# A change to a kernel

A Trainium2 kernel in Tile. Each change is traced through the code before it is run; then its result is given, and at the end why.

## The inputs

From the reference program:

~~~python
D_MODEL = 2048
BATCH = 1
SEQ = 1024
DEPTH = 1
D_MIX = D_MODEL
SB_HEADS = 8
SB_HEAD_DIM = 128
SB_WIDTH = SB_HEADS * SB_HEAD_DIM
DF_HEADS = 8
DF_QK_DIM = 64
DF_V_DIM = 2 * DF_QK_DIM
DF_WIDTH = DF_HEADS * DF_V_DIM
ROPE_DIM = DF_QK_DIM // 4
ROPE_THETA = 500000.0
PLE_DIM = 256
Q_BLOCK = 128
NORM_EPS = 1e-6
SUBLN_EPS = 1e-5
LAMBDA_STD = 0.1
IN_SIZES = (SB_WIDTH, SB_WIDTH, SB_WIDTH, SB_WIDTH,
            DF_HEADS * 2 * DF_QK_DIM, DF_HEADS * 2 * DF_QK_DIM,
            DF_WIDTH, DF_WIDTH)
IN_COLS = sum(IN_SIZES)
kernel_name = "hybrid_stickbreak_diffattn_ple"
_drawn_inputs = setup_inputs
def setup_inputs(seed: int = 0) -> dict:
    key = jax.random.key(seed)
    ks = jax.random.split(key, 16)
    f32 = jnp.float32
    nrm = lambda k, shape, scale: jax.random.normal(k, shape, f32) * scale
    return {
        "x": nrm(ks[0], (BATCH, SEQ, D_MODEL), 1.0),
        "p": nrm(ks[1], (DEPTH, BATCH, SEQ, PLE_DIM), 1.0),
        "norm_mix_g": 1.0 + nrm(ks[2], (DEPTH, D_MODEL), 0.02),
        "w_in": nrm(ks[3], (DEPTH, D_MODEL, IN_COLS), D_MODEL ** -0.5),
        "lambda_q1": nrm(ks[4], (DEPTH, DF_QK_DIM), LAMBDA_STD),
        "lambda_k1": nrm(ks[5], (DEPTH, DF_QK_DIM), LAMBDA_STD),
        "lambda_q2": nrm(ks[6], (DEPTH, DF_QK_DIM), LAMBDA_STD),
        "lambda_k2": nrm(ks[7], (DEPTH, DF_QK_DIM), LAMBDA_STD),
        "subln_g": 1.0 + nrm(ks[8], (DEPTH, DF_V_DIM), 0.02),
        "w_out": nrm(ks[9], (DEPTH, D_MIX, D_MODEL), D_MIX ** -0.5),
        "norm_ple_g": 1.0 + nrm(ks[10], (DEPTH, D_MODEL), 0.02),
        "w_ple_gate": nrm(ks[11], (DEPTH, D_MODEL, D_MODEL), D_MODEL ** -0.5),
        "w_ple_proj": nrm(ks[12], (DEPTH, PLE_DIM, D_MODEL), PLE_DIM ** -0.5),
        "norm_final_g": 1.0 + nrm(ks[13], (D_MODEL,), 0.02),
    }
def setup_inputs(seed=0):
    import zlib
    import numpy as np
    out = dict(_drawn_inputs(seed))
    spreads = {}
    factors = {'norm_mix_g': 3.93,
     'lambda_k1': 6.312,
     'lambda_q2': 6.707,
     'subln_g': 69.371,
     'norm_ple_g': 200.0,
     'norm_final_g': 21.283,
     'p': 3.172,
     'w_ple_gate': 4.517,
     'w_ple_proj': 3.175}
    for name, (base, spread) in spreads.items():
        noise = np.random.default_rng([zlib.crc32(name.encode()), seed]).standard_normal(out[name].shape)
        drawn = base * np.exp(spread * noise) if base else spread * noise
        out[name] = __import__('jax').numpy.asarray(drawn.astype(out[name].dtype))
    for name, factor in factors.items():
        out[name] = (out[name] * factor).astype(out[name].dtype)
    return out
~~~

## The kernel

This version passes the check below. Parts that the changes do not touch are left out, as marked.

~~~python
import math
from collections import deque
from contextlib import ExitStack
from functools import partial
import numpy as np
import concourse.bass as bass
import concourse.tile as tile
from concourse import mybir
from concourse import bacc as _bacc
from concourse.bass_utils import run_bass_kernel_spmd
F32 = mybir.dt.float32
F32R = mybir.dt.float32r
BF16 = mybir.dt.bfloat16
AF = mybir.ActivationFunctionType
ALU = mybir.AluOpType
AX = mybir.AxisListType
P = 128
D = 2048
S = 1024
HALF = 512
NK = D // P
H = 8
SB_SCALE = 128.0 ** -0.5
DF_SCALE = 64.0 ** -0.5
ORDER1 = [*range(16)]
ORDER0 = [*range(8, 16), *range(8)]
EPS = 1e-6
SUB_EPS = 1e-5
GAPS, GAPD = 5, 6
LATS = 12, 14
LATD = 11, 20
NORM_LAT = 11
LAM0 = 0.8 - 0.6 * math.exp(0.0)
NEG = -1.0e30
def build(nc, tc, ap):
    with ExitStack() as ctx:
        _body(ctx, nc, tc, ap)
def _body(ctx, nc, tc, ap):
    PSUM = bass.MemoryType.PSUM
    const = ctx.enter_context(tc.tile_pool(name="const", bufs=1))
    xp = ctx.enter_context(tc.tile_pool(name="xp", bufs=1))
    wp = ctx.enter_context(tc.tile_pool(name="wp", bufs=2))
    ev = ctx.enter_context(tc.tile_pool(name="ev", bufs=1))
    pp = ctx.enter_context(tc.tile_pool(name="pp", bufs=2, space=PSUM))
    dram = ctx.enter_context(tc.tile_pool(name="dram", bufs=1, space=bass.MemoryType.DRAM))
    V, G, A, T = nc.vector, nc.gpsimd, nc.scalar, nc.tensor
    gvec = const.tile([P, 3, NK], F32, name="gvec", tag="gvec")
    nc.sync.dma_start(gvec, ap["gvec"])
    ident = const.tile([P, P], F32, name="ident", tag="ident")
    masks = const.tile([P, 2, P], BF16, name="masks", tag="masks")
    subg = const.tile([P, 1], F32, name="subg", tag="subg")
    lamv = ev.tile([P, 4, 64], F32, name="lamv", tag="sm", bufs=5)
    onesr = const.tile([P, P], F32R, name="onesr", tag="onesr")
    ones = onesr.bitcast(F32)
    G.memset(ones, 1.0 / P)
    eps6 = const.tile([P, 1], F32, name="eps6", tag="eps6")
    G.memset(eps6, EPS)
    eps5 = const.tile([P, 1], F32, name="eps5", tag="eps5")
    G.memset(eps5, SUB_EPS)
    lsum = const.tile([P, 2], F32, name="lsum", tag="lsum")
    lam = const.tile([P, 1], F32, name="lam", tag="lam")
    qzs = [const.tile([P, 2, HALF], F32R, name=f"qz{i}", tag=f"qz{i}") for i in range(2)]
    nqz = [0]
    def consts_late():
        V.tensor_scalar(subg, subg, 1.0 - LAM0, None, op0=ALU.mult)
        V.tensor_tensor(lamv[:, 0::2, :], lamv[:, 0::2, :], lamv[:, 1::2, :], op=ALU.mult)
        V.reduce_sum(lsum, lamv[:, 0::2, :], axis=AX.X)
        A.activation(lsum, lsum, AF.Exp)
        V.tensor_tensor(lam, lsum[:, 0:1], lsum[:, 1:2], op=ALU.subtract)
        V.tensor_scalar(lam, lam, LAM0, None, op0=ALU.add)
    lastadd, lastx, lastw, lastsig = [None], [None], [None], [None]
    def rstd_from(ms, scale, eps_t, eps, out, t):
        A.activation(out, ms, AF.Ln, bias=eps_t[:, 0:1], scale=scale)
        A.activation(out, out, AF.Exp, scale=-0.5)
        V.scalar_tensor_tensor(t, ms, eps / scale, out, op0=ALU.add, op1=ALU.mult)
        V.scalar_tensor_tensor(t, t, -0.5 * scale, out, op0=ALU.mult, op1=ALU.mult)
        V.scalar_tensor_tensor(out, t, 1.5, out, op0=ALU.add, op1=ALU.mult)
    class SumSq:
        def __init__(self, pool, tag):
            self.acc = pool.tile([P, HALF], F32, name="ssq", tag=tag, bufs=1)
            self.first = True
            self.tail = []
        def add(self, t, eng=G):
            if self.first:
                A.activation(self.acc, t, AF.Square)
                self.first = False
            else:
                s = ev.tile([P, HALF], F32, name="sq", tag="sq", bufs=2)
                A.activation(s, t, AF.Square)
                lastadd[0] = eng.tensor_tensor(self.acc, self.acc, s, op=ALU.add)
        def add_last(self, ts):
            for t in ts:
                s = ev.tile([P, HALF], F32, name="sq", tag="sq", bufs=2)
                A.activation(s, t, AF.Square)
                self.tail.append(s)
        def rstd(self, pool, tag):
            ps = pp.tile([P, HALF], F32, name="ssps", tag="t")
            n = len(self.tail)
            T.matmul(ps, ones, self.acc, start=True, stop=n == 0)
            for i, s in enumerate(self.tail):
                T.matmul(ps, ones, s, start=False, stop=i == n - 1)
            out = pool.tile([P, HALF], F32, name="rstd", tag=tag, bufs=1)
            rstd_from(ps, 1.0 / NK, eps6, EPS, out, self.acc)
            return out
    def split_scaled(kt, src, gcol):
        h = xp.tile([P, HALF], F32R, name=f"xh{kt}", tag=f"xh{kt}")
        l = xp.tile([P, HALF], F32R, name=f"xl{kt}", tag=f"xl{kt}")
        if gcol is None:
            lastx[0] = A.copy(h, src)
            V.tensor_tensor(l, src, h.bitcast(F32), op=ALU.subtract)
        else:
            lastx[0] = A.activation(h, src, AF.Copy, scale=gcol)
            V.scalar_tensor_tensor(l, src, gcol, h.bitcast(F32), op0=ALU.mult, op1=ALU.subtract)
        return h, l
    KT = [2 * pc + k2 + 8 * kh for pc in range(4) for k2 in range(2) for kh in range(2)]
    def wprep(wsrc, pc, by_halves=False):
        raw = wp.tile([P, 2, 2, 2, P], F32, name="wraw", tag="wraw", bufs=2)
        hi = wp.tile([P, 2, 2, 2, P], F32R, name="whi", tag="whi")
        lo = wp.tile([P, 2, 2, 2, P], F32R, name="wlo", tag="wlo")
        def part(o):
            lastw[0] = nc.sync.dma_start(raw[:, o], wsrc[pc][:, o])
            A.copy(hi[:, o], raw[:, o])
            V.tensor_tensor(lo[:, o], raw[:, o], hi[:, o].bitcast(F32), op=ALU.subtract)
        part(slice(0, 1 if by_halves else 2))
        return hi, lo, partial(part, slice(1, 2))
    class Stream:
        def __init__(self):
            units = [ap["w_in"][hd][i] for order in (ORDER1, ORDER0) for hd in order for i in range(2)]
            units += [ap[n][u] for n in ("w_out", "w_gate") for _ in range(2) for u in range(8)]
            self.todo = deque((w, pc) for w in units[:-1] for pc in range(4))
            self.ready = deque()
        def prep(self, by_halves=False):
            hi, lo, second = wprep(*self.todo.popleft(), by_halves=by_halves)
            self.ready.append((hi, lo))
            return second
        def take(self):
            if not self.ready:
                self.prep()
            r = self.ready.popleft()
            if self.todo and len(self.ready) < 1:
                self.prep()
            return r
    class Side:
        def __init__(self):
            self.q = []
            self.now = 0
        def add(self, steps):
            self.q = sorted(self.q + [(self.now + t, fn) for t, fn in steps], key=lambda e: e[0])
        def tick(self):
            self.now += 1
            while self.q and self.q[0][0] < self.now:
                self.q.pop(0)[1]()
    stream = Stream()
    side = Side()
    def unit(X, acc=None):
        if acc is None:
            acc = [pp.tile([P, HALF], F32, name=f"acc{c}", tag="acc", bufs=2) for c in range(2)]
        for pc in range(4):
            hi, lo = stream.take()
            for c in range(2):
                for j in range(4):
                    k2, kh = j // 2, j % 2
                    xh, xl = X[pc * 2 + k2 + 8 * kh]
                    first = pc == 0 and j == 0
                    last = pc == 3 and j == 3
                    T.matmul(acc[c], hi[:, k2, kh, c, :], xh, start=first, stop=False)
                    T.matmul(acc[c], hi[:, k2, kh, c, :], xl, start=False, stop=False)
                    T.matmul(acc[c], lo[:, k2, kh, c, :], xh, start=False, stop=last)
                    side.tick()
        return acc
    mixed_d = dram.tile([2, NK, P, HALF], F32, name="mixed_d", tag="mixed_d")
    k_d = dram.tile([2 * H, P, 2 * HALF], F32R, name="k_d", tag="k_d")
    kl_d = dram.tile([H, P, HALF], F32R, name="kl_d", tag="kl_d")
    v_d = dram.tile([2 * H, P, 2 * HALF], F32R, name="v_d", tag="v_d")
    def attention(at, pz, half, hd, q, qz, K, KL, VV, sg, vf):
        sb = hd < H
        nkey = HALF * len(K)
        nb = nkey // P
        ws = {}
# ... lines 180 to 183 left out
        def scores(c, rb):
            z = pz.tile([P, S], F32, name="z", tag="z")
            rs = slice(rb * P, rb * P + P)
            for ki, k in enumerate(K):
                c0 = min(rb * P, HALF - 256) if ki == 0 else 0
                o = z[:, ki * HALF + c0:(ki + 1) * HALF]
                side_by_side = ki == 0 and rb == 3
                if side_by_side and sb:
                    for i in range(2):
# ... lines 193 to 203 left out
            if rb == 3:
                zm = ev.tile([P, P], F32, name="zm", tag="zm", bufs=1)
# ... lines 206 to 209 left out
        def weights(rb, c):
# ... lines 211 to 213 left out
            if sb:
                pt = at.tile([P, S], F32, name="pt", tag="pt")
                bt = at.tile([P, S], F32, name="bt", tag="bt", bufs=3)
                st = at.tile([P, S], F32, name="st", tag="st")
# ... lines 218 to 223 left out
            mx = at.tile([P, 1], F32, name="mx", tag="mx", bufs=8)
            V.reduce_max(mx, z[:, vw], axis=AX.X, negate=True)
            et = at.tile([P, S], F32, name="et", tag="pt" if c else "bt", bufs=2 if c else 3)
            l = at.tile([P, 1], F32, name="l", tag="l", bufs=8)
# ... lines 228 to 237 left out
        def values():
            vps = pp.tile([P, 4, P], F32, name="vps", tag="t")
            for j in range(4):
                T.transpose(vps[:, j, :], vf[:, j * P:(j + 1) * P], ident)
            v = at.tile([P, 2, 4, P], F32R, name="v", tag="v")
            A.copy(v[:, 0], vps)
            V.tensor_tensor(v[:, 1], vps, v[:, 0].bitcast(F32), op=ALU.subtract)
            if half == 1:
                G.dma_start(v_d[hd], v.rearrange("p a b c -> p (a b c)"))
            VV.insert(0, v)
        def turn(pr, g):
            g0 = 2 * (pr + g)
            tp = pp.tile([P, 2, 2 * P], F32, name="tp", tag="t")
# ... lines 251 to 255 left out
            wh = at.tile([P, 2, 2 * P], F32R, name="awh", tag="awh")
            wl = at.tile([P, 2, 2 * P], F32R, name="awl", tag="awl")
            if g == 0:
                lead = at.tile([P, 2, P], F32R, name="lead", tag="lead")
# ... lines 260 to 268 left out
        def mix(pr, g):
            if g == 0:
                avs[pr] = pp.tile([P, 4, P], F32, name="av", tag="t")
# ... lines 272 to 288 left out
            sm = ev.tile([P, 2, P], F32, name="sm", tag="sm", bufs=5)
# ... lines 290 to 297 left out
            sq = ev.tile([P, 2 * P], F32, name="sqv", tag="sm", bufs=5)
            A.activation(sq, av, AF.Square)
            V.scalar_tensor_tensor(sg[:, ms_], av, subg[:, 0:1], sg[:, ms_], op0=ALU.mult, op1=ALU.mult)
            sqh = ev.tile([P, 2 * P], F32R, name="sqh", tag="sm", bufs=5)
            sql = ev.tile([P, 2 * P], F32R, name="sql", tag="sm", bufs=5)
# ... lines 303 to 305 left out
        def norm(pr):
            ms_ = slice(pr * 2 * P, (pr + 1) * 2 * P)
            sq, sqh, sql = sqs[pr]
            msq = pp.tile([P, 2 * P], F32, name="msq", tag="t")
            T.matmul(msq, onesr, sqh, start=True, stop=False)
            T.matmul(msq, onesr, sql, start=False, stop=True)
            rs_ = ev.tile([P, 2 * P], F32, name="rsub", tag="sm", bufs=5)
            rstd_from(msq, 1.0, eps5, SUB_EPS, rs_, sq)
            V.tensor_tensor(sg[:, ms_], sg[:, ms_], rs_, op=ALU.mult)
            if pr == 1:
                nc.sync.dma_start(mixed_d[half, hd], sg)
# ... lines 317 to 323 left out
        last = t0 + gap * (n0 - 1)
# ... lines 325 to 337 left out
    with tc.tile_pool(name="at", bufs=2) as at, tc.tile_pool(name="pz", bufs=2, space=PSUM) as pz:
        SWAP = [i + 8 if i < 8 else i - 8 if i < 16 else i for i in range(32)]
        rstds = {}
        man = tc.manual_schedule(engines={T.engine})
        man.__enter__()
        for half in (1, 0):
            tsl = slice(half * HALF, half * HALF + HALF)
            X = {}
            if half == 1:
# ... lines 347 to 349 left out
                for i in range(8):
# ... lines 351 to 353 left out
                    x2 = at.tile([P, 2, HALF], F32, name="x2", tag=("bt", "pt", "k2", "v2")[i % 4], bufs=(3, 2, 2, 2)[i % 4])
                    src = ap["xT"].rearrange("(a k p) t -> k p a t", a=2, p=P)[kts[0], :, :, tsl]
                    if i == 0:
                        for j in range(2):
                            nc.sync.dma_start(x2[:, j, :], src[:, j, :])
                        rest_of_w()
                    elif i < 4:
                        nc.sync.dma_start(x2, src)
                    else:
                        with tc.issue_after(lastw[0].ins):
                            nc.sync.dma_start(x2, src)
                    for j in range(2):
                        kt = kts[j]
                        X[kt] = split_scaled(kt, x2[:, j, :], gvec[:, 0, kt:kt + 1])
                        xs.append(x2[:, j, :])
            else:
                for kt in KT:
                    xt = ev.tile([P, HALF], F32, name="xt", tag="xt", bufs=2)
                    nc.sync.dma_start(xt, ap["xT"][kt * P:(kt + 1) * P, tsl])
                    X[kt] = split_scaled(kt, xt, gvec[:, 0, kt:kt + 1])
            cs = at.tile([P, 2, HALF], F32, name="cs", tag="cs", bufs=1)
            if half == 0:
                G.dma_start(cs, ap["rope"][:, :, tsl])
            for hd in (ORDER0, ORDER1)[half]:
                sb = hd < H
                def f32t(nm):
                    return ev.tile([P, HALF], F32, name=nm, tag="f", bufs=4)
                if half == 1 and hd == H + 1:
                    with tc.issue_after(lastsig[0].ins):
                        A.preload_act_table_set("natural_log_exp_and_others")
                acc = unit(X)
                if half == 1 and hd == 0:
                    pinx = lastx[0]
# ... lines 387 to 404 left out
                    za = pz.tile([P, 2, HALF], F32, name="za", tag="z")
                    acc2 = unit(X, acc=[za[:, 0, :], za[:, 1, :]])
                rstd = rstds[half]
                q = at.tile([P, 2, HALF], F32R, name="q", tag="q")
                k = at.tile([P, 2, HALF + P], F32R, name="k", tag="k")
# ... lines 410 to 415 left out
                KL = None if sb else at.tile([P, 2, HALF], F32R, name="kl", tag="st")
# ... lines 417 to 451 left out
                sg = at.tile([P, HALF], F32, name="sg", tag="sg", bufs=3)
# ... lines 453 to 459 left out
                K = [k]
                VV = []
                if half == 1:
                    G.dma_start(k_d[hd].rearrange("p (a b) -> p a b", a=2), k[:, :, 0:HALF])
                    if not sb:
                        G.dma_start(kl_d[hd - H], KL[:, 0, :])
                else:
                    k2 = at.tile([P, 2, HALF], F32R, name="k2", tag="k2")
                    G.dma_start(k2.rearrange("p a b -> p (a b)"), k_d[hd])
                    if not sb:
                        G.dma_start(KL[:, 1, :], kl_d[hd - H])
                    v2 = at.tile([P, 2, 4, P], F32R, name="v2", tag="v2")
                    G.dma_start(v2.rearrange("p a b c -> p (a b c)"), v_d[hd])
                    K.append(k2)
                    VV.append(v2)
                side.add(attention(at, pz, half, hd, q, qz, K, KL, VV, sg, vf))
                if half == 1 and hd == H:
                    pin = lastw[0].ins
                    ss0 = SumSq(ev, "ssq")
                    for kt in range(NK):
                        xt = ev.tile([P, HALF], F32, name="xs", tag="xt", bufs=2)
                        with tc.issue_after(pin):
                            nc.sync.dma_start(xt, ap["xT"][kt * P:(kt + 1) * P, 0:HALF])
                        ss0.add(xt)
                if half == 1 and hd == H + 2:
                    rstds[0] = ss0.rstd(ev, "rstd0")
        h = {}
        hpair = {}
        ss = {}
        rst = {}
        H1 = (None, None, "k2", "v2", "q", "k", "v", "cs")
        H0 = ("k2", "v2", "q", "bt", "bt", "bt", "pt", "pt")
        BUFS = {"cs": 1, "bt": 3}
        def pair(nm, tag, dt=F32, shape=(P, 2, HALF)):
            return at.tile(list(shape), dt, name=nm, tag=tag, bufs=BUFS.get(tag, 2))
        def rows2(nm, u):
            return ap[nm].rearrange("(a k p) t -> k p a t", a=2, p=P)[u]
        def gained(half, ch):
            A.activation(h[half, ch], h[half, ch], AF.Copy, scale=gvec[:, 2, ch:ch + 1])
        def final(half, ts, r, us, eng=V):
            o = slice(half * HALF + ts.start, half * HALF + ts.stop)
            for u in us:
                hp = hpair.get((half, u))
                if half == 0 and u == 7:
                    for c in range(2):
                        t = h[half, u + 8 * c][:, ts]
                        V.scalar_tensor_tensor(t, t, gvec[:, 2, u + 8 * c:u + 8 * c + 1], r, op0=ALU.mult, op1=ALU.mult)
                elif hp is not None:
                    t = hp[:, :, ts]
                    eng.tensor_tensor(t, t, r.unsqueeze(1).to_broadcast([P, 2, ts.stop - ts.start]), op=ALU.mult)
                else:
                    for c in range(2):
                        t = h[half, u + 8 * c][:, ts]
                        eng.tensor_tensor(t, t, r, op=ALU.mult)
                        nc.sync.dma_start(ap["out"][(u + 8 * c) * P:(u + 8 * c + 1) * P, o], t)
                if hp is not None:
                    nc.sync.dma_start(rows2("out", u)[:, :, o], hp[:, :, ts])
        for half in (1, 0):
            tsl = slice(half * HALF, half * HALF + HALF)
            X = {}
            for kt in KT:
                mt = ev.tile([P, HALF], F32, name="mt", tag="xt", bufs=2)
                nc.sync.dma_start(mt, mixed_d[half, kt])
                X[kt] = split_scaled(kt, mt, None)
            ss[half] = SumSq(ev, "ssq")
            for u in range(8):
                acc = unit(X)
                if half == 1 and u == 1:
                    man.__exit__(None, None, None)
                tag = (H0, H1)[half][u]
                if tag:
                    hp = pair(f"h{half}_{u}", tag)
                    nc.sync.dma_start(hp, rows2("xT", u)[:, :, tsl])
                    hpair[half, u] = hp
                    hc = [hp[:, c, :] for c in range(2)]
                else:
                    hc = []
                    for c in range(2):
                        t = ev.tile([P, HALF], F32, name=f"h1_{u}_{c}", tag="f", bufs=4)
                        ch = u + 8 * c
                        nc.sync.dma_start(t, ap["xT"][ch * P:(ch + 1) * P, tsl])
                        hc.append(t)
                for c in range(2):
                    t = hc[c]
                    V.tensor_tensor(t, acc[c], t, op=ALU.add)
                    ss[half].add(t)
                    h[half, u + 8 * c] = t
            rst[half] = ss[half].rstd(ev, f"rstd{half}")
        ph = pair("ph", "k", F32R)
        pl = pair("pl", "v", F32R)
        for half in (1, 0):
            tsl = slice(half * HALF, half * HALF + HALF)
            rstd = rst[half]
            praw = wp.tile([P, 2, HALF], F32, name="praw", tag="wraw", bufs=2)
            nc.sync.dma_start(praw, ap["pT"].rearrange("(k p) t -> p k t", p=P)[:, :, tsl])
            A.copy(ph, praw)
            V.tensor_tensor(pl, praw, ph.bitcast(F32), op=ALU.subtract)
            X = {}
            for kt in KT:
                X[kt] = split_scaled(kt, h[half, kt], gvec[:, 1, kt:kt + 1])
            s2 = SumSq(ev, "ssq")
            for u in range(8):
                wr = wp.tile([P, 2, 2, P], F32, name="pw", tag="wraw", bufs=2)
                nc.sync.dma_start(wr, ap["w_pp"][u])
                wh = at.tile([P, 2, 2, P], F32R, name="pwh", tag="awh")
                wl = at.tile([P, 2, 2, P], F32R, name="pwl", tag="awl")
                A.copy(wh, wr)
                V.tensor_tensor(wl, wr, wh.bitcast(F32), op=ALU.subtract)
                ple = pz.tile([P, 2, HALF], F32, name="ple", tag="z")
                for c in range(2):
                    for k in range(2):
                        T.matmul(ple[:, c, :], wh[:, k, c, :], ph[:, k, :], start=k == 0, stop=False)
                        T.matmul(ple[:, c, :], wh[:, k, c, :], pl[:, k, :], start=False, stop=False)
                        T.matmul(ple[:, c, :], wl[:, k, c, :], ph[:, k, :], start=False, stop=k == 1)
                pls = pair("pls", "st")
                A.copy(pls, ple)
                if half == 0 and u == 7:
                    break
                acc = unit(X)
                for c in range(2):
                    ch = u + 8 * c
                    gt = at.tile([P, HALF], F32, name="gt", tag="sg", bufs=3)
                    V.tensor_tensor(gt, acc[c], rstd, op=ALU.mult)
                    sgi = A.activation(gt, gt, AF.Sigmoid)
                    V.tensor_tensor(gt, gt, pls[:, c, :], op=ALU.mult)
                    vi = V.tensor_tensor(h[half, ch], h[half, ch], gt, op=ALU.add)
                    if u < 7:
                        s2.add(h[half, ch])
                        gained(half, ch)
                if half == 0 and u < 4:
                    with tc.issue_after(vi.ins):
                        final(1, slice(0, HALF), rest, (2 * u, 2 * u + 1))
            if half == 1:
                with tc.issue_after(sgi.ins):
                    A.preload_act_table_set("natural_log_exp_and_others")
                s2.add_last([h[half, 7], h[half, 15]])
# ... lines 596 to 599 left out
        for pc in range(4):
            raw = wp.tile([P, 2, 2, 2, P], F32, name="wraw", tag="wraw", bufs=2)
            nc.sync.dma_start(raw, ap["w_gate"][7][pc])
            for k2 in range(2):
                kk = 2 * pc + k2
                if kk < 2:
                    hl = [ev.tile([P, 2, 2, P], F32R, name=f"wz{kk}_{i}", tag="f", bufs=4) for i in range(2)]
# ... lines 607 to 612 left out
        Q = HALF // 2
        for tq in range(2):
            ts = slice(tq * Q, tq * Q + Q)
            acc = [pp.tile([P, Q], F32, name=f"acq{c}", tag="acc", bufs=2) for c in range(2)]
# ... lines 617 to 625 left out
            ms = pp.tile([P, Q], F32, name="ssps", tag="t")
            T.matmul(ms, ones, s2.acc[:, ts], start=True, stop=False)
            for c in range(2):
                t = h[0, 7 + 8 * c][:, ts]
                gt = at.tile([P, Q], F32, name="gt", tag="sg", bufs=3)
# ... lines 631 to 634 left out
                s = ev.tile([P, Q], F32, name="sq", tag="sq", bufs=2)
# ... lines 636 to 639 left out
            r2 = ev.tile([P, Q], F32, name="r2", tag="sm", bufs=5)
            r3 = ev.tile([P, Q], F32, name="r3", tag="sm", bufs=5)
            rstd_from(ms, 1.0 / NK, eps6, EPS, r2, r3)
            if tq == 0:
                final(0, ts, r2, range(8), eng=G)
            else:
                final(0, ts, r2, (0, 1, 2), eng=G)
                final(0, ts, r2, (3, 7, 4, 5, 6))
def _layout(x, p, norm_mix_g, w_in, lambda_q1, lambda_k1, lambda_q2, lambda_k2, subln_g,
            w_out, norm_ple_g, w_ple_gate, w_ple_proj, norm_final_g):
    c = np.ascontiguousarray
    def wsq(w):
        return c(w[0].reshape(2, 4, 2, P, 2, 8, P).transpose(5, 1, 3, 2, 0, 4, 6))
    a = {}
    a["xT"] = c(x[0].T[:, ::-1])
    a["pT"] = c(p[0, 0].T[:, ::-1])
    a["w_in"] = c(w_in[0].reshape(2, 4, 2, P, 2, 2, 2, 8, P).transpose(4, 7, 5, 1, 3, 2, 0, 6, 8).reshape(16, 2, 4, P, 2, 2, 2, P))
    a["w_out"] = wsq(w_out)
    a["w_gate"] = wsq(w_ple_gate)
    a["w_pp"] = c(w_ple_proj[0].reshape(2, P, 2, 8, P).transpose(3, 1, 0, 2, 4))
    a["gvec"] = c(np.stack([g.reshape(NK, P).T for g in (norm_mix_g[0], norm_ple_g[0], norm_final_g)], axis=1))
    a["subg"] = c(subln_g.reshape(P, 1))
    a["lamv"] = c(np.broadcast_to(np.stack([lambda_q1[0], lambda_k1[0], lambda_q2[0], lambda_k2[0]])[None], (P, 4, 64)))
    a["ident"] = np.eye(P, dtype=np.float32)
    bf = mybir.dt.np(BF16)
    i = np.arange(P)
    m = np.zeros((P, 2, P), np.float32)
    m[:, 0, :] = np.where(i[None, :] > i[:, None], 0.0, NEG)
    m[:, 1, :] = np.where(i[None, :] >= i[:, None], 0.0, NEG)
    a["masks"] = m.astype(bf)
    pos = np.arange(S - 1, -1, -1, dtype=np.float32)
# ... lines 671 to 682 left out
def kernel(**inputs):
    arrays = _layout(**{k: np.asarray(v) for k, v in inputs.items()})
    nc = _bacc.Bacc("TRN2", target_bir_lowering=False, num_devices=1, dynamic_dma_scratch_size=4096)
    aps = {k: nc.dram_tensor(k, v.shape, mybir.dt.from_np(v.dtype), kind="ExternalInput").ap() for k, v in arrays.items()}
    aps["out"] = nc.dram_tensor("out_0_dram", (D, S), F32, kind="ExternalOutput").ap()
    with tile.TileContext(nc, schedule_with_timeline_sim=True) as tc:
        build(nc, tc, aps)
    if not nc.is_finalized():
        nc.finalize()
    r = run_bass_kernel_spmd(nc, [arrays], core_ids=[0])
    o = np.asarray(r.results[0]["out_0_dram"]).reshape(D, S)
    return np.ascontiguousarray(o[:, ::-1].T)[None]
~~~

## The check

Each version is built for the chip and then run in the instruction-level simulator with its race detector on. The run must end, and the outputs must be finite and agree with the reference within bounds. A version can fail by a data race, a semaphore race, a deadlock, NaN or inf, wrong values, a read of memory that it has not written, or a refusal by the build. The simulator fills memory that was never written with NaN and refuses most reads of bytes that still belong to an earlier tile. Tile gives a tile its slot at its first write; tiles of one tag take their slots in the order in which the code first writes them, while other ready work may be reordered; a deadlock over slots is found when the kernel is built.

## Change 1, to the kernel above

~~~diff
--- before.py
+++ after.py
@@ -102,9 +102,10 @@
             out = pool.tile([P, HALF], F32, name="rstd", tag=tag, bufs=1)
             rstd_from(ps, 1.0 / NK, eps6, EPS, out, self.acc)
             return out
-    def split_scaled(kt, src, gcol):
-        h = xp.tile([P, HALF], F32R, name=f"xh{kt}", tag=f"xh{kt}")
-        l = xp.tile([P, HALF], F32R, name=f"xl{kt}", tag=f"xl{kt}")
+    def split_scaled(kt, src, gcol, place=None):
+        place = kt if place is None else place
+        h = xp.tile([P, HALF], F32R, name=f"xh{kt}", tag=f"xh{place}")
+        l = xp.tile([P, HALF], F32R, name=f"xl{kt}", tag=f"xl{place}")
         if gcol is None:
             lastx[0] = A.copy(h, src)
             V.tensor_tensor(l, src, h.bitcast(F32), op=ALU.subtract)
@@ -126,9 +127,12 @@
     class Stream:
         def __init__(self):
             units = [ap["w_in"][hd][i] for order in (ORDER1, ORDER0) for hd in order for i in range(2)]
-            units += [ap[n][u] for n in ("w_out", "w_gate") for _ in range(2) for u in range(8)]
+            self.todo = deque((w, pc) for w in units for pc in range(4))
+            self.ready = deque()
+        def gates(self):
+            units = [ap["w_gate"][u] for _ in range(2) for u in range(8)]
             self.todo = deque((w, pc) for w in units[:-1] for pc in range(4))
-            self.ready = deque()
+            self.prep()
         def prep(self, by_halves=False):
             hi, lo, second = wprep(*self.todo.popleft(), by_halves=by_halves)
             self.ready.append((hi, lo))
@@ -169,9 +173,27 @@
                     side.tick()
         return acc
     mixed_d = dram.tile([2, NK, P, HALF], F32, name="mixed_d", tag="mixed_d")
+    comb_d = dram.tile([2, 4, 4, P, HALF], F32, name="comb_d", tag="comb_d")
+    h_d = dram.tile([2, NK, P, HALF], F32, name="h_d", tag="h_d")
+    ple_d = dram.tile([2, NK, P, HALF], F32, name="ple_d", tag="ple_d")
     k_d = dram.tile([2 * H, P, 2 * HALF], F32R, name="k_d", tag="k_d")
     kl_d = dram.tile([H, P, HALF], F32R, name="kl_d", tag="kl_d")
     v_d = dram.tile([2 * H, P, 2 * HALF], F32R, name="v_d", tag="v_d")
+    KA = [[(8 + i, 12 + i) for i in range(4)], [(i, 4 + i) for i in range(4)]]
+    def combine(ph, i):
+        a, b = KA[ph][i]
+        t = []
+        for src in (mixed_d[0, a], mixed_d[0, b], mixed_d[1, a], mixed_d[1, b]):
+            x = ev.tile([P, HALF], F32, name="cmb", tag="xt", bufs=4)
+            nc.sync.dma_start(x, src)
+            t.append(x)
+        a21, a22, a11, a12 = t
+        G.tensor_tensor(a22, a21, a22, op=ALU.add)
+        G.tensor_tensor(a21, a21, a11, op=ALU.subtract)
+        G.tensor_tensor(a11, a22, a11, op=ALU.subtract)
+        G.tensor_tensor(a12, a12, a11, op=ALU.subtract)
+        for j, x in enumerate((a22, a11, a21, a12)):
+            nc.sync.dma_start(comb_d[ph, j, i], x)
     def attention(at, pz, half, hd, q, qz, K, KL, VV, sg, vf):
         sb = hd < H
         nkey = HALF * len(K)
@@ -368,7 +390,7 @@
                         xs.append(x2[:, j, :])
             else:
                 for kt in KT:
-                    xt = ev.tile([P, HALF], F32, name="xt", tag="xt", bufs=2)
+                    xt = ev.tile([P, HALF], F32, name="xt", tag="xt", bufs=4)
                     nc.sync.dma_start(xt, ap["xT"][kt * P:(kt + 1) * P, tsl])
                     X[kt] = split_scaled(kt, xt, gvec[:, 0, kt:kt + 1])
             cs = at.tile([P, 2, HALF], F32, name="cs", tag="cs", bufs=1)
@@ -477,19 +499,203 @@
                     pin = lastw[0].ins
                     ss0 = SumSq(ev, "ssq")
                     for kt in range(NK):
-                        xt = ev.tile([P, HALF], F32, name="xs", tag="xt", bufs=2)
+                        xt = ev.tile([P, HALF], F32, name="xs", tag="xt", bufs=4)
                         with tc.issue_after(pin):
                             nc.sync.dma_start(xt, ap["xT"][kt * P:(kt + 1) * P, 0:HALF])
                         ss0.add(xt)
                 if half == 1 and hd == H + 2:
                     rstds[0] = ss0.rstd(ev, "rstd0")
+                if half == 0 and hd >= H:
+                    for kt in (2 * (hd - H), 2 * (hd - H) + 1):
+                        for hf in range(2):
+                            with tc.issue_after(lastw[0].ins):
+                                nc.sync.dma_start(h_d[hf, kt], ap["xT"][kt * P:(kt + 1) * P, hf * HALF:hf * HALF + HALF])
+                if half == 0 and 1 <= hd < 5:
+                    combine(0, hd - 1)
+        PX = {}
+        for i, (hf, k) in enumerate((hf, k) for hf in (1, 0) for k in range(2)):
+            pt_ = ev.tile([P, HALF], F32, name="pin", tag="xt", bufs=4)
+            nc.sync.dma_start(pt_, ap["pT"][k * P:(k + 1) * P, hf * HALF:hf * HALF + HALF])
+            PX[hf, k] = split_scaled(f"p{i}", pt_, None, place=KT[i])
+        PLACE = {
+            "A11": [("x", kt) for kt in KT[4:8]],
+            "S2": [("x", kt) for kt in KT[8:12]],
+            "A12": [("x", kt) for kt in KT[12:16]],
+            "S1": [("at", t) for t in ("q", "k", "k2", "v2")],
+            "S3": [("at", t) for t in ("v", "pt", "pt", "q")],
+            "A22": [("at", t) for t in ("k", "k2", "v2", "v")],
+            "S4": [("x", kt) for kt in KT[0:4]],
+        }
+        BUFS = {"cs": 1, "bt": 3}
+        XC = {}
+        def operand(ph, nm, i):
+            where, t = PLACE[nm][i]
+            a, b = KA[ph][i]
+            src = {"A11": mixed_d[1, a], "A12": mixed_d[1, b], "A22": mixed_d[0, b]}.get(nm)
+            if src is None:
+                src = comb_d[ph, ("S1", "S2", "S3", "S4").index(nm), i]
+            if where == "x":
+                hi = xp.tile([P, HALF], F32R, name=f"c{nm}h", tag=f"xh{t}")
+                lo = xp.tile([P, HALF], F32R, name=f"c{nm}l", tag=f"xl{t}")
+            else:
+                hl = at.tile([P, 2, HALF], F32R, name=f"c{nm}", tag=t, bufs=2)
+                hi, lo = hl[:, 0, :], hl[:, 1, :]
+            raw = lo.bitcast(F32)
+            nc.sync.dma_start(raw, src)
+            A.copy(hi, raw)
+            V.tensor_tensor(lo, raw, hi.bitcast(F32), op=ALU.subtract)
+            XC[nm, i] = hi, lo
+        def operands(ph, nm, ii=range(4)):
+            for i in ii:
+                operand(ph, nm, i)
+        for nm in ("A11", "S2", "A12", "S1"):
+            operands(0, nm)
+        operands(0, "S3", [0])
+        def ple_unit(u, wide):
+            wr = wp.tile([P, 2, 2, P], F32, name="pw", tag="wraw", bufs=2)
+            nc.sync.dma_start(wr, ap["w_pp"][u])
+            wh = wp.tile([P, 2, 2, P], F32R, name="pwh", tag="whi")
+            wl = wp.tile([P, 2, 2, P], F32R, name="pwl", tag="wlo")
+            A.copy(wh, wr)
+            V.tensor_tensor(wl, wr, wh.bitcast(F32), op=ALU.subtract)
+            for hf in (1, 0):
+                if hf == 1 and wide:
+                    z = pz.tile([P, 2, HALF], F32, name="plz", tag="z")
+                for c in range(2):
+                    o = z[:, c, :] if hf == 1 and wide else pp.tile([P, HALF], F32, name="pla", tag="acc", bufs=2)
+                    for k in range(2):
+                        xh, xl = PX[hf, k]
+                        T.matmul(o, wh[:, k, c, :], xh, start=k == 0, stop=False)
+                        T.matmul(o, wh[:, k, c, :], xl, start=False, stop=False)
+                        T.matmul(o, wl[:, k, c, :], xh, start=False, stop=k == 1)
+                        side.tick()
+                    s = ev.tile([P, HALF], F32, name="pls", tag="f", bufs=4)
+                    A.copy(s, o)
+                    nc.sync.dma_start(ple_d[hf, u + 8 * c], s)
+        for u in range(8):
+            ple_unit(u, u > 1)
+        while side.q:
+            side.tick()
+        USE = ("A11", "S2", "A12", "S1", "S3", "A22", "S4")
+        WRING = [("wp", "whi"), ("at", "bt"), ("wp", "wlo"), ("at", "bt"), ("wp", "whi"), ("at", "bt"), ("wp", "wlo"),
+                 ("at", "st"), ("at", "cs"), ("at", "st")]
+        wn = [0]
+        wq = {}
+        def wparts(key, src):
+            pool, tag = WRING[wn[0] % len(WRING)]
+            wn[0] += 1
+            if pool == "wp":
+                t = wp.tile([P, 2, 4 * P], F32R, name="wpr", tag=tag)
+            else:
+                t = at.tile([P, 2, 4 * P], F32R, name="wpr", tag=tag, bufs=BUFS.get(tag, 2))
+            A.copy(t[:, 0], src)
+            V.tensor_tensor(t[:, 1], src, t[:, 0].bitcast(F32), op=ALU.subtract)
+            wq[key] = t
+        def wsteps(u, ph):
+            raw = {}
+            def load():
+                for kh in range(2):
+                    raw[kh] = wp.tile([P, 2, 4 * P], F32, name="wraw", tag="wraw", bufs=2)
+                    nc.sync.dma_start(raw[kh], ap["w_out"][u, ph, kh])
+            def diff(nm, tag, a, b):
+                t = at.tile([P, 4 * P], F32, name=nm, tag=tag)
+                V.tensor_tensor(t, a, b, op=ALU.subtract)
+                raw[nm] = t
+                return t
+            def b11():
+                load()
+                wparts((u, ph, "A11"), raw[0][:, 0])
+                raw["T1"] = diff("T1", "awh", raw[0][:, 1], raw[0][:, 0])
+            def t2():
+                wparts((u, ph, "S2"), diff("T2", "awl", raw[1][:, 1], raw["T1"]))
+            def t3():
+                wparts((u, ph, "S3"), diff("T3", "awh", raw[0][:, 1], raw[1][:, 1]))
+            def t4():
+                wparts((u, ph, "A22"), diff("T4", "awl", raw[1][:, 0], raw["T2"]))
+            return [b11, t2, lambda: wparts((u, ph, "A12"), raw[1][:, 0]), lambda: wparts((u, ph, "S1"), raw["T1"]),
+                    t3, t4, lambda: wparts((u, ph, "S4"), raw[1][:, 1])]
+        wtodo = deque(st_ for ph in range(2) for u in range(8) for st_ in wsteps(u, ph))
+        def wahead(n):
+            for _ in range(n):
+                if wtodo:
+                    wtodo.popleft()()
+        def product(u, ph, nm, o, start):
+            t = wq.pop((u, ph, nm))
+            for k in range(4):
+                xh, xl = XC[nm, k]
+                w = slice(k * P, k * P + P)
+                T.matmul(o, t[:, 0, w], xh, start=start and k == 0, stop=False)
+                T.matmul(o, t[:, 0, w], xl, start=False, stop=False)
+                T.matmul(o, t[:, 1, w], xh, start=False, stop=k == 3)
+            if u == 7 and ph == 0:
+                operands(1, nm)
+            wahead(1)
+        def put(o, hf, ch):
+            G.dma_start(h_d[hf, ch], o, accum_op=ALU.add)
+        def ftile():
+            return ev.tile([P, HALF], F32, name="hc", tag="f", bufs=4)
+        operands(0, "S3", range(1, 4))
+        operands(0, "A22")
+        operands(0, "S4")
+        wahead(7)
+        prev = None
+        def rest_of(st_, first):
+            u, ph, b, c, s1, u2 = st_
+            if first:
+                product(u, ph, "A22", b, False)
+                o = ftile()
+                V.tensor_tensor(o, b, s1, op=ALU.add)
+                put(o, 0, u)
+            else:
+                product(u, ph, "S4", c, False)
+                o = ftile()
+                V.tensor_tensor(o, c, u2, op=ALU.add)
+                put(o, 1, u + 8)
+        for ph in range(2):
+            for u in range(8):
+                a = pp.tile([P, HALF], F32, name="pa", tag="acc", bufs=2)
+                product(u, ph, "A11", a, True)
+                s1 = ev.tile([P, HALF], F32, name="s1", tag="sq", bufs=2)
+                A.copy(s1, a)
+                if prev:
+                    rest_of(prev, True)
+                bc = pz.tile([P, 2, HALF], F32, name="pbc", tag="z")
+                b, c = bc[:, 0, :], bc[:, 1, :]
+                product(u, ph, "S2", b, True)
+                u2 = at.tile([P, HALF], F32, name="u2", tag="sg", bufs=3)
+                V.tensor_tensor(u2, b, s1, op=ALU.add)
+                if prev:
+                    rest_of(prev, False)
+                last = ph == 1 and u == 7
+                def p2():
+                    product(u, ph, "A12", a, False)
+                    o = ftile()
+                    A.copy(o, a)
+                    put(o, 1, u)
+                if not last:
+                    p2()
+                product(u, ph, "S1", c, True)
+                product(u, ph, "S3", b, False)
+                u3 = at.tile([P, HALF], F32, name="u3", tag="sg", bufs=3)
+                V.tensor_tensor(u3, b, s1, op=ALU.add)
+                if last:
+                    p2()
+                o = ftile()
+                V.tensor_tensor(o, c, u3, op=ALU.add)
+                put(o, 0, u + 8)
+                prev = u, ph, b, c, s1, u2
+                if ph == 0 and 1 <= u < 5:
+                    combine(1, u - 1)
+        stream.gates()
+        rest_of(prev, True)
+        rest_of(prev, False)
+        man.__exit__(None, None, None)
         h = {}
         hpair = {}
         ss = {}
         rst = {}
-        H1 = (None, None, "k2", "v2", "q", "k", "v", "cs")
+        H1 = ("k", "v", "k2", "v2", "q", "k", "v", "cs")
         H0 = ("k2", "v2", "q", "bt", "bt", "bt", "pt", "pt")
-        BUFS = {"cs": 1, "bt": 3}
         def pair(nm, tag, dt=F32, shape=(P, 2, HALF)):
             return at.tile(list(shape), dt, name=nm, tag=tag, bufs=BUFS.get(tag, 2))
         def rows2(nm, u):
@@ -499,83 +705,40 @@
         def final(half, ts, r, us, eng=V):
             o = slice(half * HALF + ts.start, half * HALF + ts.stop)
             for u in us:
-                hp = hpair.get((half, u))
+                hp = hpair[half, u]
                 if half == 0 and u == 7:
                     for c in range(2):
                         t = h[half, u + 8 * c][:, ts]
                         V.scalar_tensor_tensor(t, t, gvec[:, 2, u + 8 * c:u + 8 * c + 1], r, op0=ALU.mult, op1=ALU.mult)
-                elif hp is not None:
+                else:
                     t = hp[:, :, ts]
                     eng.tensor_tensor(t, t, r.unsqueeze(1).to_broadcast([P, 2, ts.stop - ts.start]), op=ALU.mult)
-                else:
-                    for c in range(2):
-                        t = h[half, u + 8 * c][:, ts]
-                        eng.tensor_tensor(t, t, r, op=ALU.mult)
-                        nc.sync.dma_start(ap["out"][(u + 8 * c) * P:(u + 8 * c + 1) * P, o], t)
-                if hp is not None:
-                    nc.sync.dma_start(rows2("out", u)[:, :, o], hp[:, :, ts])
+                nc.sync.dma_start(rows2("out", u)[:, :, o], hp[:, :, ts])
+        GP = KT[4:] + KT[:4]
         for half in (1, 0):
             tsl = slice(half * HALF, half * HALF + HALF)
             X = {}
-            for kt in KT:
-                mt = ev.tile([P, HALF], F32, name="mt", tag="xt", bufs=2)
-                nc.sync.dma_start(mt, mixed_d[half, kt])
-                X[kt] = split_scaled(kt, mt, None)
             ss[half] = SumSq(ev, "ssq")
+            for i, kt in enumerate(KT):
+                xt = ev.tile([P, HALF], F32, name="hx", tag="xt", bufs=4)
+                nc.sync.dma_start(xt, h_d[half, kt])
+                X[kt] = split_scaled(kt, xt, gvec[:, 1, kt:kt + 1], place=GP[i])
+                ss[half].add(xt, eng=V if half == 1 and i % 2 else G)
+            s2 = SumSq(ev, "ssq2")
             for u in range(8):
-                acc = unit(X)
-                if half == 1 and u == 1:
-                    man.__exit__(None, None, None)
-                tag = (H0, H1)[half][u]
-                if tag:
-                    hp = pair(f"h{half}_{u}", tag)
-                    nc.sync.dma_start(hp, rows2("xT", u)[:, :, tsl])
-                    hpair[half, u] = hp
-                    hc = [hp[:, c, :] for c in range(2)]
-                else:
-                    hc = []
-                    for c in range(2):
-                        t = ev.tile([P, HALF], F32, name=f"h1_{u}_{c}", tag="f", bufs=4)
-                        ch = u + 8 * c
-                        nc.sync.dma_start(t, ap["xT"][ch * P:(ch + 1) * P, tsl])
-                        hc.append(t)
+                hp = pair(f"h{half}_{u}", (H0, H1)[half][u])
+                nc.sync.dma_start(hp, h_d[half].rearrange("(a k) p t -> k p a t", a=2)[u])
+                hpair[half, u] = hp
                 for c in range(2):
-                    t = hc[c]
-                    V.tensor_tensor(t, acc[c], t, op=ALU.add)
-                    ss[half].add(t)
-                    h[half, u + 8 * c] = t
-            rst[half] = ss[half].rstd(ev, f"rstd{half}")
-        ph = pair("ph", "k", F32R)
-        pl = pair("pl", "v", F32R)
-        for half in (1, 0):
-            tsl = slice(half * HALF, half * HALF + HALF)
-            rstd = rst[half]
-            praw = wp.tile([P, 2, HALF], F32, name="praw", tag="wraw", bufs=2)
-            nc.sync.dma_start(praw, ap["pT"].rearrange("(k p) t -> p k t", p=P)[:, :, tsl])
-            A.copy(ph, praw)
-            V.tensor_tensor(pl, praw, ph.bitcast(F32), op=ALU.subtract)
-            X = {}
-            for kt in KT:
-                X[kt] = split_scaled(kt, h[half, kt], gvec[:, 1, kt:kt + 1])
-            s2 = SumSq(ev, "ssq")
-            for u in range(8):
-                wr = wp.tile([P, 2, 2, P], F32, name="pw", tag="wraw", bufs=2)
-                nc.sync.dma_start(wr, ap["w_pp"][u])
-                wh = at.tile([P, 2, 2, P], F32R, name="pwh", tag="awh")
-                wl = at.tile([P, 2, 2, P], F32R, name="pwl", tag="awl")
-                A.copy(wh, wr)
-                V.tensor_tensor(wl, wr, wh.bitcast(F32), op=ALU.subtract)
-                ple = pz.tile([P, 2, HALF], F32, name="ple", tag="z")
-                for c in range(2):
-                    for k in range(2):
-                        T.matmul(ple[:, c, :], wh[:, k, c, :], ph[:, k, :], start=k == 0, stop=False)
-                        T.matmul(ple[:, c, :], wh[:, k, c, :], pl[:, k, :], start=False, stop=False)
-                        T.matmul(ple[:, c, :], wl[:, k, c, :], ph[:, k, :], start=False, stop=k == 1)
+                    h[half, u + 8 * c] = hp[:, c, :]
                 pls = pair("pls", "st")
-                A.copy(pls, ple)
+                nc.sync.dma_start(pls, ple_d[half].rearrange("(a k) p t -> k p a t", a=2)[u])
                 if half == 0 and u == 7:
                     break
                 acc = unit(X)
+                if u == 0:
+                    rst[half] = ss[half].rstd(ev, f"rstd{half}")
+                    rstd = rst[half]
                 for c in range(2):
                     ch = u + 8 * c
                     gt = at.tile([P, HALF], F32, name="gt", tag="sg", bufs=3)
@@ -654,7 +817,7 @@
     a["xT"] = c(x[0].T[:, ::-1])
     a["pT"] = c(p[0, 0].T[:, ::-1])
     a["w_in"] = c(w_in[0].reshape(2, 4, 2, P, 2, 2, 2, 8, P).transpose(4, 7, 5, 1, 3, 2, 0, 6, 8).reshape(16, 2, 4, P, 2, 2, 2, P))
-    a["w_out"] = wsq(w_out)
+    a["w_out"] = c(w_out[0].reshape(2, 2, 4, P, 2, 8, P)[::-1].transpose(5, 0, 1, 3, 4, 2, 6).reshape(8, 2, 2, P, 2, 4 * P))
     a["w_gate"] = wsq(w_ple_gate)
     a["w_pp"] = c(w_ple_proj[0].reshape(2, P, 2, 8, P).transpose(3, 1, 0, 2, 4))
     a["gvec"] = c(np.stack([g.reshape(NK, P).T for g in (norm_mix_g[0], norm_ple_g[0], norm_final_g)], axis=1))
~~~

### Trace

1. Diff inventory, in order.
 - `split_scaled` gains `place`, which picks the xp tags.
 - `Stream` drops `w_out`. `gates()` refills `todo` with `w_gate`.
 - New DRAM tiles `comb_d`, `h_d`, `ple_d`; new `KA` and `combine` (ev tag `xt`, now `bufs=4`).
 - Half 0 loads and `xs` also use `xt` with `bufs=4`. `h_d` is seeded from `xT`; `combine(0, hd - 1)` runs in heads 1 to 4.
 - New `PX`, `PLACE`, `operand`, `ple_unit`, `WRING`, `wparts`, `wsteps`, `product`, `put`, `rest_of`: tags xh/xl, q, k, k2, v, v2, pt, bt, st, cs, awh, awl, whi, wlo, wraw, xt, f, sq, sg, and PSUM acc and z.
 - The later phase reads `h_d` and `ple_d`. `s2 = SumSq(ev, "ssq2")` is a new ev tag.
 - The `w_out` layout changes.

2. Is the seven-product algebra right? In `combine`, a22 becomes A21+A22 = S1, a21 becomes A21-A11 = -S3, a11 becomes S1-A11 = S2, and a12 becomes A12-S2 = S4. They are stored as `(a22, a11, a21, a12)`, which matches ("S1","S2","S3","S4"). On the weight side T1 = B12-B11, T2 = B22-T1, "T3" = B12-B22 (negated, so S3·T3 keeps its sign), and "T4" = B21-T2 (negated). Then b + s1 = P1+P6+P7-P4 goes to `put(o, 0, u)`; c + u2 = P5+P3+P1+P6 goes to (1, u+8); c + u3 goes to (0, u+8); a = P1+P2 goes to (1, u). All four are the right blocks.

3. Do the weight rows match `KA`? `reshape(2, 2, 4, P, 2, 8, P)[::-1]` puts rows 1024 and up at ph 0. There kh 0, i is tile 8+i and kh 1, i is 12+i, as in `KA[0]`. The transpose gives (u, ph, kh, p, c, i, m), and `w = slice(k * P, k * P + P)` takes i = k. The indices agree.

4. Are accumulation bits lost? b and c are `bc[:, 0, :]` and `bc[:, 1, :]`, 2 KiB each, so separate banks. S2 starts b; S3 and A22 add to it. S1 starts c; S4 adds. A11 starts a; A12 adds. The Trainium skill's PSUM page limits a first-matmul clear to its own bank and says that hardware permits a synchronised read of a partial sum, so the mid-group reads `A.copy(s1, a)` and u2 are legal on the chip.

5. Are mixed tiles written before they are read? `combine(0, 0)` at hd = 1 needs heads 8 and 12; ORDER0 has 13, 14, 15, 0 and 1 behind 12. At hd = 4 it needs 15, with five heads behind. A head has 2 units × 32 = 64 ticks, so about 256 ticks or more pass, against gaps of 6 over eight blocks plus latencies near 11 to 20. `combine(1, …)` comes after `while side.q: side.tick()`. Some step times are in lines left out, but the margin is several heads.

6. Does the weight ring deadlock? The ring has 10 places: whi 2, bt 3, wlo 2, st 2, cs 1, exactly the slots of those tags. Seven items are prepared first, then one per product. Item m, prepared after m-6 products, finds a slot of its tag free if the items of that tag up to m-10 are consumed by then. The consumption order is 0,1,2,3,4,7,5,8,6,9,…; for m = 12, six products have consumed 0 to 4 and 7, and item 2 is among them. The last A22 is item 110, in whi; `stream.gates()` then needs the whi slot of item 104, which is S4 of u = 6 and is consumed inside u = 7. No cycle appears.

7. Are `h_d` accumulations ordered and legal? `G.dma_start(h_d[hf, ch], o, accum_op=ALU.add)` is issued from GpSimd, where the skill's DMA page places accumulation. The seed write and the two phases touch the same DRAM tile region, so Tile's tracking orders each after the previous one.

8. Does SBUF still hold everything? Growth per partition is `xt` 2 to 4 slots of 2048 (+4096) and `ssq2` (+2048), so 6144 bytes. The total is formed from the printed tags.
 - const: gvec 192, ident 512, masks 512, onesr 512, five small tiles at 32 = 160, qz 2×4096 = 8192. Sum 10080.
 - xp: 32 × 2048 = 65536.
 - wp: wraw, whi, wlo, each 2×4096. Sum 24576.
 - ev: sm 5×1024 = 5120, sq 4096, xt 8192, ssq 2048, ssq2 2048, f 8192, zm 512, rstd0 and rstd1 4096. Sum 34304.
 - at: q, k2, v, v2, pt, st at 8192 each = 49152; k 2×5120 = 10240; bt 12288; cs 4096; sg 6144; awh and awl 8192; lead 2048; mx and l 512. Sum 92672.
 Together: 10080 + 65536 + 24576 + 34304 + 92672 = 227168 bytes.

9. What is the limit? The Trainium skill's SBUF page gives 224 KiB = 229376 bytes active per partition, less the DMA descriptor scratch, normally 16 KiB per partition. The kernel sets `dynamic_dma_scratch_size=4096`, which leaves 225280 if the setting is per partition. The earlier version totals 227168 - 6144 = 221024. That exceeds the about 208 KiB of a 16 KiB scratch and fits 225280, which agrees with the smaller carveout being the reason for the setting. The new total exceeds 225280 by 1888 bytes.

10. Does any removed or shared tag pay that back? The deleted `praw`, `pwh`, `pwl`, `ph`, `pl` and `mt` used wraw, awh, awl, k, v and xt, all still sized by other tiles. k stays 5120 because of `HALF + P`. All five pools stay open together, `at` inside the others. The `xt` growth alone would reach 225120, 160 under; `"ssq2"` adds the 2048 that crosses. Tiles in lines left out can only raise the sum.

11. Weighing. Algebra, layout, banks, ring order and DRAM order close. The space sum does not: 227168 against 225280, certain on every schedule and met at the build. The remaining doubt is whether the scratch is deducted as 4096 per partition, since against the raw 229376 the kernel would fit. The forecast is a refusal by the build for lack of SBUF space.

Verdict before the run: the build refuses it (chance of passing: 33 in 100).

### Result

The version was refused by the build.

~~~text
ValueError: Not enough space for pool "at" with 90.5 kb per partition, max_allocated=0 in MemoryType.SB. There was 88.5 kb per partition left
  Pool allocated at kernel.py:360
  line 852, in kernel: build(nc, tc, aps)
  line 36, in build: with ExitStack() as ctx:
~~~

## Why change 1 failed

Another version passed the same check. Against the failing version:

~~~diff
--- before.py
+++ after.py
@@ -76,8 +76,8 @@
         V.scalar_tensor_tensor(t, t, -0.5 * scale, out, op0=ALU.mult, op1=ALU.mult)
         V.scalar_tensor_tensor(out, t, 1.5, out, op0=ALU.add, op1=ALU.mult)
     class SumSq:
-        def __init__(self, pool, tag):
-            self.acc = pool.tile([P, HALF], F32, name="ssq", tag=tag, bufs=1)
+        def __init__(self, pool, tag, bufs=1):
+            self.acc = pool.tile([P, HALF], F32, name="ssq", tag=tag, bufs=bufs)
             self.first = True
             self.tail = []
         def add(self, t, eng=G):
@@ -624,9 +624,9 @@
             for k in range(4):
                 xh, xl = XC[nm, k]
                 w = slice(k * P, k * P + P)
-                T.matmul(o, t[:, 0, w], xh, start=start and k == 0, stop=False)
-                T.matmul(o, t[:, 0, w], xl, start=False, stop=False)
-                T.matmul(o, t[:, 1, w], xh, start=False, stop=k == 3)
+                T.matmul(o, t[:, 0, w], xh, start=start and k == 0, stop=False, skip_group_check=True)
+                T.matmul(o, t[:, 0, w], xl, start=False, stop=False, skip_group_check=True)
+                T.matmul(o, t[:, 1, w], xh, start=False, stop=k == 3, skip_group_check=True)
             if u == 7 and ph == 0:
                 operands(1, nm)
             wahead(1)
@@ -718,13 +718,13 @@
         for half in (1, 0):
             tsl = slice(half * HALF, half * HALF + HALF)
             X = {}
-            ss[half] = SumSq(ev, "ssq")
+            ss[half] = SumSq(ev, "f", 4)
             for i, kt in enumerate(KT):
                 xt = ev.tile([P, HALF], F32, name="hx", tag="xt", bufs=4)
                 nc.sync.dma_start(xt, h_d[half, kt])
                 X[kt] = split_scaled(kt, xt, gvec[:, 1, kt:kt + 1], place=GP[i])
                 ss[half].add(xt, eng=V if half == 1 and i % 2 else G)
-            s2 = SumSq(ev, "ssq2")
+            s2 = SumSq(ev, "ssq")
             for u in range(8):
                 hp = pair(f"h{half}_{u}", (H0, H1)[half][u])
                 nc.sync.dma_start(hp, h_d[half].rearrange("(a k) p t -> k p a t", a=2)[u])
~~~

The pools together ask for more SBUF than is left when `at` is placed. The message gives `at` as 90.5 kb per partition with 88.5 kb left, a shortfall of 2.0 kb. The printed tags give the same size for `at`: 49152 + 10240 + 12288 + 4096 + 6144 + 8192 + 2048 + 512 = 92672 bytes, which is 90.5 × 1024. The change leaves `at` at that size and grows `ev`. The `xt` tag goes from `bufs=2` to `bufs=4`, adding 4096 bytes, and `s2 = SumSq(ev, "ssq2")` creates a tag of its own, adding 2048. Each distinct tag holds its own slots, so the new name costs a whole tile even though `ss[half]` holds `ssq` beside it.

In the passing version `ss[half] = SumSq(ev, "f", 4)` borrows a slot of the existing four-slot `f` tag, `s2` goes back to `"ssq"`, and the `bufs` parameter lets the tag keep its count. The 2048 bytes vanish, which equals the shortfall, while the `xt` growth stays. That is a cure.

The rule, that a pool must fit in what remains, comes from the message; the sizes come from the code.

On a chip. The build refuses this version, so no program exists and nothing reaches a chip.

The trace in hindsight. The forecast was right, and by the right cause: steps 8 to 10. The sum for `at`, 92672 bytes, recounts exactly to the message's 90.5 kb, and the result settles the open doubt of step 11: the full 229376 bytes are not available. Two figures differ from the message taken at face value. Step 9 says "exceeds 225280 by 1888 bytes"; the message shows 2.0 kb, 2048. Step 10 says "160 under"; 88.5 kb plus the 2048 of `ssq2` is 90.5 kb, so `xt` growth alone would fit with nothing to spare. The limit of 225280 was inferred from `dynamic_dma_scratch_size=4096`; lines left out may explain the 160 bytes, but rounding to one decimal would not, since 225280 would have left 88.66 kb for `at`. Step 4 closed accumulation on bank rules alone; the passing version adds `skip_group_check=True` there, so whether a group check would object without it is not shown.

To carry over. When a change adds buffers to a tag or gives a second live accumulator a new tag, add up every pool in bytes per partition against SBUF less the DMA scratch; here one 2048-byte tag made the difference.
